# Adaptive-norm transformer block with two attention branches and top-4 mixture of experts

A Trainium2 kernel in Tile, and a series of changes to it. Each change is traced through the code, then its result is given.

The kernel modulates and normalises 256 tokens, runs a differential-attention branch and a gated linear-attention branch, merges them through `w_out`, and routes each token to four of 32 experts. The projections by `w_in`, `w_branch_a`, `w_branch_b` and `w_out` split each operand into a high and a low `F32R` part and add three matmuls in PSUM with `mm3`. SBUF holds 16 arena pieces of 8 KiB, which stream weights through `slots`, the pools `const` and `small`, and a right-hand pool that is `late` until `lctx.close()` and `mo` after it. Each expert gathers its tokens with one-hot matmuls, runs gate-up, SwiGLU and down, and adds the weighted result to `acc` or, at the end, to the `fin` banks; tokens beyond 64 go through `more` in a conditional block and tokens beyond 96 through `rest_of`. Tile's slots and semaphores order the engines, and the eight PSUM banks are divided 4, 2 and 2 among `psa`, `psb` and `psc`.

## The inputs

The reference program's inputs, by name, type and shape:

~~~text
x: float32 [1, 256, 1024]
c: float32 [1, 1024]
w_mod: float32 [1, 1024, 6144]
b_mod: float32 [1, 6144]
norm_pre_mix: float32 [1, 1024]
norm_post_mix: float32 [1, 1024]
w_in: float32 [1, 1024, 5632]
da_lambda_q1: float32 [1, 64]
da_lambda_k1: float32 [1, 64]
da_lambda_q2: float32 [1, 64]
da_lambda_k2: float32 [1, 64]
da_subln: float32 [1, 128]
hg_lb_logits: float32 [2, 512]
hg_norm: float32 [1, 128]
w_branch_a: float32 [1, 512, 1024]
w_branch_b: float32 [1, 512, 1024]
w_out: float32 [1, 1024, 1024]
norm_pre_ffn: float32 [1, 1024]
norm_post_ffn: float32 [1, 1024]
router_w: float32 [1, 1024, 32]
router_b: float32 [1, 32]
w_gate_up: float32 [1, 32, 1024, 2048]
b_gate_up: float32 [1, 32, 2048]
w_down: float32 [1, 32, 1024, 1024]
b_down: float32 [1, 32, 1024]
~~~

## The kernel

This version passes the check below. Parts that the changes do not touch are left out, as marked.

~~~python
import math
from collections import deque
from contextlib import ExitStack
import numpy as np
import concourse.bass as bass
import concourse.tile as tile
from concourse import mybir
from concourse.masks import make_identity
from concourse._compat import with_exitstack
F32 = mybir.dt.float32
F32R = mybir.dt.float32r
BF16 = mybir.dt.bfloat16
I32 = mybir.dt.int32
AF = mybir.ActivationFunctionType
ALU = mybir.AluOpType
AX = mybir.AxisListType
ET = mybir.EngineType
PSUM = bass.MemoryType.PSUM
P = 128
D = 1024
S = 256
KD = D // P
NT = S // P
NE = 32
TOPK = 4
DFF = 1024
H = 4
EPS = 1e-6
LIMIT = 7.0
ALPHA = 1.702
LAMBDA_INIT = 0.8 - 0.6 * math.exp(0.0)
CH = 64
C = 64
CA = 96
KI = 2
EB = 2
BIG = 3.0e38
NA = 16
NM = 2
LASTS = 27
NEG = float(np.finfo(np.float32).min)
@with_exitstack
def kernel_body(ctx, tc, a, out, dump=None):
    nc = tc.nc
    dump = dump or (lambda n, t: None)
    const = ctx.enter_context(tc.tile_pool(name="const", bufs=1, side="left"))
    arena = ctx.enter_context(tc.tile_pool(name="arena", bufs=1, side="left"))
    small = ctx.enter_context(tc.tile_pool(name="small", bufs=4, side="left"))
    lctx = ExitStack()
    late = lctx.enter_context(tc.tile_pool(name="late", bufs=1, side="right"))
    psa = ctx.enter_context(tc.tile_pool(name="psa", bufs=4, space=PSUM))
    psb = ctx.enter_context(tc.tile_pool(name="psb", bufs=2, space=PSUM))
    psc = ctx.enter_context(tc.tile_pool(name="psc", bufs=2, space=PSUM))
    def bank(pool, *shape):
        t = pool.tile([P, 512], F32, name="bank")
        if not shape:
            return t
        if len(shape) == 2:
            return t[:, : shape[0] * shape[1]].rearrange("p (a b) -> p a b", b=shape[1])
        return t[:, : shape[0]]
    piece = lambda i, dt=F32: (arena if i < NA else mo).tile([P, 2048], dt, name="piece", tag=f"ar{i}", bufs=1)
    held = {}
    def ar(i):
        if i not in held:
            held[i] = piece(i)
        return held[i]
    slots = deque()
    def use(*pieces):
        slots.clear()
        slots.extend(pieces)
    def chunk(src, *shape):
        v = part(spot(), 0, *shape)
        nc.sync.dma_start(v, src)
        return v
    def spot():
        slots.rotate(-1)
        return piece(slots[-1])
    def part(t, off, *shape):
        t = ar(t) if isinstance(t, int) else t
        v = t[:, off : off + int(np.prod(shape))]
        if len(shape) == 2:
            return v.rearrange("p (a b) -> p a b", b=shape[1])
        if len(shape) == 3:
            return v.rearrange("p (a b c) -> p a b c", b=shape[1], c=shape[2])
        return v
    parts = deque((11, 12, 13))
    def split(v, n, m):
        hi = late.tile([P, 2048], F32R, name="hi", bufs=3).rearrange("p (a b) -> p a b", b=m)
        nc.scalar.copy(hi, v)
        lo = piece(parts[0], F32R).rearrange("p (a b) -> p a b", b=m)
        parts.rotate(-1)
        nc.vector.tensor_tensor(lo, v, hi.bitcast(F32), ALU.subtract)
        return hi, lo
    def mm3(out, lhs, rhs, start, stop):
        (ah, al), (bh, bl) = lhs, rhs
        nc.tensor.matmul(out, ah, bh, start=start, stop=False, skip_group_check=True)
        nc.tensor.matmul(out, ah, bl, start=False, stop=False, skip_group_check=True)
        nc.tensor.matmul(out, al, bh, start=False, stop=stop, skip_group_check=True)
# ... lines 99 to 101 left out
    crow = late.tile([KD, P], F32, name="crow")
    nc.sync.dma_start(crow, as_rows(a["c"]))
    x = const.tile([P, NT, D], F32, name="x")
    nc.sync.dma_start(x, a["x"].rearrange("(t p) d -> p t d", p=P))
    vec = late.tile([P, P], F32, name="vec")
# ... lines 107 to 113 left out
    ident = const.tile([P, P], F32, name="ident")
    make_identity(nc, ident)
    mhalf = const.tile([P, 8], F32, name="mhalf")
    nc.gpsimd.memset(mhalf, -0.5)
    ones = late.tile([P, P], F32, name="ones")
    nc.gpsimd.memset(ones, 1.0)
    lower = late.tile([P, P], F32, name="lower")
    nc.gpsimd.affine_select(out=lower, in_=ones, pattern=[[1, P]], compare_op=ALU.is_gt, fill=0.0,
                            base=0, channel_multiplier=-1)
    iota = const.tile([P, S + CA], F32, name="iota")
    nc.gpsimd.iota(iota, pattern=[[1, S + CA]], base=1, channel_multiplier=0, allow_small_or_imprecise_dtypes=True)
    xn2 = const.tile([P, NT, D], F32, name="xn2")
    acc = const.tile([P, NT, D], F32, name="acc")
    gw2 = const.tile([P, KD], F32, name="gw2")
    s2 = late.tile([P, D], F32, name="s2")
    bgu = const.tile([96, 2 * DFF], BF16, name="bgu")
    sel = const.tile([96, NE], BF16, name="sel")
    cols = late.tile([P, P], F32, name="cols")
    modc = const.tile([P, 32], F32, name="modc")
    sa1 = late.tile([P, KD], F32, name="sa1")
    sa2 = const.tile([P, KD], F32, name="sa2")
    posm = const.tile([P, NT, NE], F32, name="posm")
    gates = const.tile([P, NT, NE], F32, name="gates")
    counts = const.tile([1, NE + 1], I32, name="counts")
# ... lines 138 to 142 left out
    def rot(n, *shape):
        t, off, size, bufs = {"t0": (4, 0, 512, 2), "t1": (4, 1024, 512, 2), "t2": (5, 0, 512, 2), "at": (5, 1024, 256, 2)}[n]
        turn[n] = (turn.get(n, -1) + 1) % bufs
        return part(t, off + size * turn[n], *shape)
    def rstd_of(ss, n, dim):
        v = small.tile([P, 8], F32, name="rs_v")[:, :n]
        r = small.tile([P, 8], F32, name="rs_r")[:, :n]
        nc.vector.tensor_scalar(v, ss, 1.0 / dim, EPS, ALU.mult, ALU.add)
        nc.gpsimd.tensor_tensor(r, v, mhalf[:, :n], ALU.pow)
        return r
    def square_mean(junk, v, ms):
        nc.scalar.activation(junk, v, AF.Square, scale=D**-0.5, accum_out=ms)
    def rstd_of_halves(ms):
        v = small.tile([P, 1], F32, name="rh_v")
        r = small.tile([P, 1], F32, name="rh_r")
        nc.vector.scalar_tensor_tensor(v, ms[:, 0:1], EPS, ms[:, 1:2], ALU.add, ALU.add)
        nc.gpsimd.tensor_tensor(r, v, mhalf[:, 0:1], ALU.pow)
        return r
    pt = bank(psb, KD)
    nc.tensor.transpose(pt, crow, ident[0:KD, 0:KD])
    csil = late.tile([P, KD], F32, name="csil")
    first = nc.scalar.activation(csil, pt, AF.Sigmoid)
    nc.vector.tensor_tensor(csil, pt, csil, ALU.mult)
    csx = late.tile([P, KD, 32], F32, name="csx")
# ... lines 167 to 172 left out
    ssx = late.tile([P, NT], F32, name="ssx")
# ... lines 174 to 180 left out
    def mod_loads(h):
        ws = []
        for i in range(KD // 2):
            w = part(piece(slots.popleft()), 0, 2, 2, 512)
            for m in range(2):
                nc.sync.dma_start(w[:, m], rows(a["w_mod"], 2 * P * i, 2)[:, :, 512 * (2 * m + h) : 512 * (2 * m + h + 1)])
            ws.append(w)
        return ws
    def mod_half(h, ws):
# ... lines 190 to 193 left out
        m = late.tile([P, 512], F32, name="modrow")
# ... lines 195 to 204 left out
    def transposed_cols(src, kp, pool):
        ph = bank(pool, 2, S)
        for k in range(2):
            for t in range(NT):
                nc.tensor.transpose(ph[:, k, t * P : (t + 1) * P], src[:, t, (2 * kp + k) * P : (2 * kp + k + 1) * P], ident)
        return ph
    hTh, hTl = (part(piece(i, F32R), 0, KD, S) for i in (14, 15))
    def normed(kp):
        ph = transposed_cols(xn2, kp, psc)
        f = late.tile([P, 512], F32, name="f", bufs=2).rearrange("p (k s) -> p k s", k=2)
        for i in range(2):
            ki = slice(2 * kp + i, 2 * kp + i + 1)
            nc.scalar.activation(hTh[:, 2 * kp + i], ph[:, i], AF.Identity, bias=sh1[:, ki], scale=sa1[:, ki])
            nc.vector.tensor_scalar(f[:, i], ph[:, i], sa1[:, ki], sh1[:, ki], ALU.mult, ALU.add)
        ks = slice(2 * kp, 2 * kp + 2)
        return nc.vector.tensor_tensor(hTl[:, ks], f, hTh[:, ks].bitcast(F32), ALU.subtract)
    def win_half(i, kh):
        return split(chunk(rows(a["w_in"], 512 * kh, 4)[:, :, 512 * i : 512 * (i + 1)], 4, 512), 4, 512)
    def win(i):
        return [win_half(i, kh) for kh in range(2)]
    def proj(w):
        pp = [bank(psa) for t in range(NT)]
        for kh, (wh, wl) in enumerate(w):
            for t in range(NT):
                ts = slice(t * P, (t + 1) * P)
                for k in range(4):
                    K = 4 * kh + k
                    mm3(pp[t], (hTh[:, K, ts], hTl[:, K, ts]), (wh[:, k], wl[:, k]), K == 0, K == KD - 1)
        return pp
    def proj_T(pp, kh, w):
        wh, wl = w
        for h in range(H):
            hs = slice(h * P, (h + 1) * P)
            for k in range(4):
                K = 4 * kh + k
                mm3(pp[h // 2][:, h % 2], (wh[:, k, hs], wl[:, k, hs]), (hTh[:, K], hTl[:, K]), K == 0 and h % 2 == 0, K == KD - 1)
# ... lines 241 to 257 left out
    lamv = late.tile([P, 4, 64], F32, name="lamv")
    for i, n in enumerate(("da_lambda_q1", "da_lambda_q2", "da_lambda_k1", "da_lambda_k2")):
        nc.sync.dma_start(lamv[:, i], one_row(a[n]).to_broadcast([P, 64]))
    rope = late.tile([P, 2, NT, 64], F32, name="rope")
    nc.sync.dma_start(rope[:, 0], a["rope_cos"].rearrange("(t p) d -> p t d", p=P))
    nc.sync.dma_start(rope[:, 1], a["rope_sin"].rearrange("(t p) d -> p t d", p=P))
    rw = late.tile([P, KD, NE], F32, name="rw")
    nc.sync.dma_start(rw, a["router_w"].rearrange("(k p) e -> p k e", p=P))
    rb = late.tile([P, NE], F32, name="rb")
# ... lines 267 to 282 left out
    selr = late.tile([96, NE], F32, name="selr")
# ... lines 284 to 288 left out
    def vec_sum(c0, rest):
        ga = home("s8", D)
        def step(kk):
            w = chunk(rows(a["w_mod"], kk * 2 * P, 2)[:, :, c0 : c0 + D], 2, D)
            for k in range(2):
                c = csil[:, 2 * kk + k : 2 * kk + k + 1]
                if kk + k:
                    nc.vector.scalar_tensor_tensor(ga, w[:, k], c, ga, ALU.mult, ALU.add)
                else:
                    nc.vector.tensor_scalar(ga, w[:, k], c, None, ALU.mult)
        def last():
            pc = bank(psb, KD)
            for k in range(KD):
                nc.tensor.matmul(pc[:, k : k + 1], ga[:, k * P : (k + 1) * P], ones[:, 0:1], start=True, stop=True)
            rest(pc)
        return [lambda kk=kk: step(kk) for kk in range(KD // 2)] + [last]
    def rows_of(v, pool):
        banks = [bank(pool) for n in range(2)]
        for k in range(KD):
            nc.tensor.matmul(banks[k // 4][:, k % 4 * P : (k % 4 + 1) * P], v[:, k : k + 1].to_broadcast([P, P]), ident, start=True, stop=True)
        return banks
    sh2, sc2 = modc[:, 16:24], modc[:, 24:32]
    gw1c = late.tile([P, KD], F32, name="gw1c")
    gw1 = home("s4", D)
    def shift(pc):
        nc.vector.tensor_tensor(sh2, pc, b_sh2, ALU.add)
    def scale(pc):
        nc.vector.tensor_tensor(sc2, pc, b_sc2, ALU.add)
        nc.vector.scalar_tensor_tensor(sa2, sc2, 1.0, npf, ALU.add, ALU.mult)
    def gate2(pc):
        nc.vector.tensor_tensor(gw2, pc, b_g2, ALU.add)
        nc.vector.tensor_tensor(gw2, gw2, npost2, ALU.mult)
    def gate1(pc):
        nc.vector.tensor_tensor(gw1c, pc, b_g1, ALU.add)
        nc.vector.tensor_tensor(gw1c, gw1c, npost1, ALU.mult)
        for n, pg in enumerate(rows_of(gw1c, psb)):
            nc.scalar.copy(gw1[:, 512 * n : 512 * (n + 1)], pg)
    side = deque(vec_sum(3 * D, shift) + vec_sum(4 * D, scale) + vec_sum(5 * D, gate2) + vec_sum(2 * D, gate1))
    def aside(n):
        for _ in range(min(n, len(side))):
            side.popleft()()
    lamp = late.tile([P, 2, 64], F32, name="lamp")
    nc.vector.tensor_tensor(lamp, lamv[:, 0:2], lamv[:, 2:4], ALU.mult)
    lams = late.tile([P, 4], F32, name="lams")
    nc.vector.tensor_reduce(lams[:, 0:2], lamp, AX.X, ALU.add)
    lame = late.tile([P, 4], F32, name="lame")
    nc.scalar.activation(lame[:, 0:2], lams[:, 0:2], AF.Exp)
    nlam = late.tile([P, 1], F32, name="nlam")
    nc.vector.tensor_tensor(nlam, lame[:, 1:2], lame[:, 0:1], ALU.subtract)
    nc.vector.tensor_scalar(nlam, nlam, -LAMBDA_INIT, None, ALU.add)
    subs = late.tile([P, 1], F32, name="subs")
    nc.vector.tensor_scalar(subs, cols[:, 88:89], 1.0 - LAMBDA_INIT, None, ALU.mult)
    lbm = late.tile([P, H], F32, name="lbm")
    nc.vector.tensor_tensor(lbm, cols[:, 80:84], cols[:, 84:88], ALU.max)
    lbd = late.tile([P, 2, H], F32, name="lbd")
    nc.vector.tensor_tensor(lbd[:, 0], cols[:, 80:84], lbm, ALU.subtract)
    nc.vector.tensor_tensor(lbd[:, 1], cols[:, 84:88], lbm, ALU.subtract)
    lbe = late.tile([P, 2, H], F32, name="lbe")
    nc.scalar.activation(lbe, lbd, AF.Exp)
    lb = late.tile([P, H], F32, name="lb")
    olb = late.tile([P, H], F32, name="olb")
    nc.vector.tensor_tensor(lb, lbe[:, 0], lbe[:, 1], ALU.add)
    nc.vector.reciprocal(lb, lb)
    nc.vector.tensor_tensor(lb, lb, lbe[:, 0], ALU.mult)
    nc.vector.tensor_scalar(olb, lb, -1.0, 1.0, ALU.mult, ALU.add)
# ... lines 354 to 366 left out
    nc.vector.tensor_scalar(kk_, ft, -1.0, 1.0, ALU.mult, ALU.add)
    flat = lambda t: t.rearrange("p h s -> p (h s)")
    nc.vector.tensor_tensor_scan(flat(G), flat(reset), flat(lf), 0.0, ALU.mult, ALU.add)
    eG, qt = t4("s6"), t4("s7")
    nc.scalar.activation(eG, G, AF.Exp)
    nc.vector.tensor_tensor(qt, qs, eG, ALU.mult)
    kt, kd = t4("s1"), t4("s0")
    nc.scalar.activation(kt, G, AF.Exp, scale=-1.0)
    nc.vector.tensor_tensor(kt, kk_, kt, ALU.mult)
    by_chunk = lambda t: t.rearrange("p h (n c) -> p (h n) c", c=CH)
    nc.vector.tensor_tensor(by_chunk(kd), by_chunk(G)[:, :, CH - 1 : CH].to_broadcast([P, 4 * H, CH]), by_chunk(G), ALU.subtract)
    nc.scalar.activation(kd, kd, AF.Exp)
    nc.vector.tensor_tensor(kd, kk_, kd, ALU.mult)
    def roped(i, dst):
# ... lines 381 to 411 left out
    cm = late.tile([P, P], F32, name="cm")
    nc.gpsimd.affine_select(out=cm, in_=ones, pattern=[[1, P]], compare_op=ALU.is_ge, fill=0.0, base=0, channel_multiplier=-1)
    nc.gpsimd.memset(cm[0:CH, CH:P], 0.0)
    cmask = part(5, 1536, H, P).bitcast(I32)
    nc.gpsimd.tensor_copy(cmask, cm[:, None, :].to_broadcast([P, H, P]))
    AT = home("s0", NT, H, P)
    nc.gpsimd.memset(AT, 0.0)
    for t in range(NT):
        pa = bank(psb, H, P)
        for h in range(H):
            sl = slice(t * P, (t + 1) * P)
            nc.tensor.matmul(pa[:, h], kt[:, h, sl], qt[:, h, sl], start=True, stop=True)
        nc.vector.copy_predicated(AT[:, t], cmask, pa)
# ... lines 425 to 441 left out
    for b in range(NT):
        nk = (b + 1) * P
        pb = part(2, 0, H, 2 * nk).rearrange("p h (m s) -> p h m s", m=2) if b else home("s6", H, 2 * nk).rearrange("p h (m s) -> p h m s", m=2)
        sm = late.tile([P, H, 2], F32, name=f"sm{b}")
        for hp in range(2):
            for m in range(2):
# ... lines 448 to 452 left out
                nm = small.tile([P, 2], F32, name="nm")
                nc.vector.tensor_reduce(nm, ps, AX.X, ALU.max)
                nc.vector.tensor_scalar(nm, nm, -0.125, None, ALU.mult)
                for i in range(2):
                    h = 2 * hp + i
                    nc.scalar.activation(pb[:, h, m], ps[:, i], AF.Exp, bias=nm[:, i : i + 1], scale=0.125, accum_out=sm[:, h, m : m + 1])
        ri = late.tile([P, H, 2], F32, name=f"ri{b}")
        nc.vector.reciprocal(ri, sm)
        cf = late.tile([P, H], F32, name=f"cf{b}")
        nc.vector.tensor_tensor(cf, sm[:, :, 0], ri[:, :, 1], ALU.mult)
        nc.vector.tensor_scalar(cf, cf, nlam, None, ALU.mult)
        ab = home("s5", H, nk) if b else part(3, 1536, H, nk)
        for h in range(H):
# ... lines 466 to 468 left out
    def head_rstd(src):
        sq5 = rot("t1", 512)
        ss = small.tile([P, H], F32, name="ssb")
        nc.scalar.activation(sq5, src.rearrange("p h v -> p (h v)"), AF.Square)
        nc.vector.tensor_reduce(ss, sq5.rearrange("p (h v) -> p h v", h=H), AX.X, ALU.add)
        return rstd_of(ss, H, P)
    sg = home("s2", NT, 512)
# ... lines 476 to 480 left out
    for t in range(NT):
        po = bank(psc, H, P)
        for h in range(H):
            hs = slice(h * P, (h + 1) * P)
            nc.tensor.matmul(po[:, h], AT[:, t, h], vi[:, t, hs], start=True, stop=False, skip_group_check=True)
            for n in range(2 * t, 2 * t + 2):
# ... lines 487 to 490 left out
        for h in range(H):
            hs = slice(h * P, (h + 1) * P)
            nc.vector.scalar_tensor_tensor(yb[:, t, hs], po[:, h], r[:, h : h + 1], sg[:, t, hs], ALU.mult, ALU.mult)
    siga, sigb = xn2, acc
    def gate(i, dst, n):
        for t, pp in enumerate(proj(win(i))):
            nc.scalar.activation(dst[:, t, 512 * n : 512 * (n + 1)], pp, AF.Sigmoid)
# ... lines 498 to 500 left out
    for b in range(NT):
# ... lines 502 to 511 left out
        for h in range(H):
            nc.vector.tensor_scalar(oo[:, h], po[:, h], den[b][:, h, 0:1], None, ALU.mult)
        r = head_rstd(oo)
        for h in range(H):
            nc.vector.tensor_scalar(ya[:, b, h * P : (h + 1) * P], oo[:, h], r[:, h : h + 1], None, ALU.mult)
    gate(8, siga, 1)
    aside(2)
    slots.remove(6)
    yT = []
    for src, i, scale in ((yb, 1, cols[:, 89:90]), (ya, 6, subs)):
        dst = piece(i, F32R)
        dh, dl = part(dst, 0, H, S), part(dst, 1024, H, S)
        for t in range(NT):
            ts = slice(t * P, (t + 1) * P)
            pr = bank(psb, H, P)
            for h in range(H):
                nc.tensor.transpose(pr[:, h], src[:, t, h * P : (h + 1) * P], ident)
            f = late.tile([P, 512], F32, name="f", bufs=2).rearrange("p (h s) -> p h s", h=H)
            nc.scalar.activation(f, pr, AF.Copy, scale=scale)
            nc.scalar.copy(dh[:, :, ts], f)
            nc.vector.tensor_tensor(dl[:, :, ts], f, dh[:, :, ts].bitcast(F32), ALU.subtract)
# ... lines 533 to 538 left out
    for n in range(2):
        ns = slice(512 * n, 512 * (n + 1))
        wb, wa = [split(chunk(rows(a[w], 0, 4)[:, :, ns], 4, 512), 4, 512) for w in ("w_branch_b", "w_branch_a")]
        for t in range(NT):
            ts = slice(t * P, (t + 1) * P)
            for (wh, wl), (yh, yl), sig in ((wb, yT[0], sigb), (wa, yT[1], siga)):
                pp = bank(psa)
                for h in range(H):
                    mm3(pp, (yh[:, h, ts], yl[:, h, ts]), (wh[:, h], wl[:, h]), h == 0, h == H - 1)
                nc.vector.tensor_tensor(sig[:, t, ns], pp, sig[:, t, ns], ALU.mult)
            nc.vector.tensor_tensor(siga[:, t, ns], siga[:, t, ns], sigb[:, t, ns], ALU.add)
    mg = siga
    slots.insert(2, 1)
    slots.insert(3, 6)
    mTh, mTl = hTh, hTl
    for kp in range(KD // 2):
        ph = transposed_cols(mg, kp, psa)
        ks = slice(2 * kp, 2 * kp + 2)
        nc.scalar.copy(mTh[:, ks], ph)
        nc.vector.tensor_tensor(mTl[:, ks], ph, mTh[:, ks].bitcast(F32), ALU.subtract)
    py = [[bank(psa) for n in range(2)] for t in range(NT)]
    junk = lambda: late.tile([P, 512], BF16, name="junk", bufs=2)
    my = late.tile([P, NT, 2], F32, name="my")
    for n in range(2):
        ns = slice(512 * n, 512 * (n + 1))
        wo = [split(chunk(rows(a["w_out"], 512 * kh, 4)[:, :, ns], 4, 512), 4, 512) for kh in range(2)]
        for t in range(NT):
            ts = slice(t * P, (t + 1) * P)
            for K in range(KD):
                wh, wl = wo[K // 4]
                mm3(py[t][n], (mTh[:, K, ts], mTl[:, K, ts]), (wh[:, K % 4], wl[:, K % 4]), K == 0, K == KD - 1)
            square_mean(junk(), py[t][n], my[:, t, n : n + 1])
            nc.vector.tensor_tensor(py[t][n], py[t][n], gw1[:, ns], ALU.mult)
    rwm = late.tile([P, KD, NE], F32, name="rwm")
    nc.vector.tensor_tensor(rwm, rw, sa2.unsqueeze(2).to_broadcast([P, KD, NE]), ALU.mult)
    pl = bank(psb, NE)
    for k in range(KD):
        nc.tensor.matmul(pl, sh2[:, k : k + 1].to_broadcast([P, P]), rw[:, k], start=k == 0, stop=k == KD - 1)
    nc.vector.tensor_tensor(rb, pl, rb, ALU.add)
    lg, top = const.tile([P, NT, NE], F32, name="lg"), const.tile([P, NT, 8], F32, name="top")
    mask = const.tile([P, NT, NE], F32, name="mask")
    for t in range(NT):
        r = rstd_of_halves(my[:, t])
        mx = small.tile([P, 2], F32, name="mx")
        for n in range(2):
            ns = slice(512 * n, 512 * (n + 1))
            nc.vector.scalar_tensor_tensor(x[:, t, ns], py[t][n], r, x[:, t, ns], ALU.mult, ALU.add)
            square_mean(junk(), x[:, t, ns], mx[:, n : n + 1])
        hT2 = acc[:, t].rearrange("p (k s) -> p k s", k=KD)
        for n in range(2):
            ph = bank(psc, 4, P)
            for k in range(4):
                nc.tensor.transpose(ph[:, k], x[:, t, (4 * n + k) * P : (4 * n + k + 1) * P], ident)
            (nc.vector.tensor_copy if n else nc.scalar.copy)(hT2[:, 4 * n : 4 * n + 4], ph)
        r2 = rstd_of_halves(mx)
        nc.scalar.activation(xn2[:, t], x[:, t], AF.Copy, scale=r2)
        pl = bank(psb, NE)
        for k in range(KD):
            nc.tensor.matmul(pl, hT2[:, k], rwm[:, k], start=k == 0, stop=k == KD - 1)
        nc.vector.scalar_tensor_tensor(lg[:, t], pl, r2, rb, ALU.mult, ALU.add)
        nc.vector.max(top[:, t], lg[:, t])
        nc.vector.memset(top[:, t, TOPK:8], BIG)
        rep = late.tile([P, NE], F32, name="rep", bufs=2)
        nc.vector.match_replace(rep, top[:, t], lg[:, t], -BIG)
        nc.vector.tensor_tensor(mask[:, t], rep, lg[:, t], ALU.not_equal)
    for t in range(NT):
        pr = bank(psb, NE)
        if t:
            nc.tensor.matmul(pr, ones, mask[:, 0], start=True, stop=False)
        nc.tensor.matmul(pr, lower, mask[:, t], start=t == 0, stop=True)
        nc.vector.scalar_tensor_tensor(posm[:, t], pr, 1.0, mask[:, t], ALU.add, ALU.mult)
    pr = bank(psb, NE)
    for t in range(NT):
        nc.tensor.matmul(pr, ones, mask[:, t], start=t == 0, stop=t == NT - 1)
    nc.vector.tensor_copy(counts[:, 0:NE], pr[0:1])
    nc.vector.tensor_reduce(counts[:, NE : NE + 1], pr[0:1], AX.X, ALU.max)
    def softmax():
        for t in range(NT):
            nv = small.tile([P, 1], F32, name="nv")
            nc.vector.tensor_scalar(nv, top[:, t, 0:1], -1.0, None, ALU.mult)
            ex = small.tile([P, NE], F32, name="ex", bufs=2)
            nc.scalar.activation(ex, lg[:, t], AF.Exp, bias=nv)
            nc.vector.tensor_tensor(ex, ex, mask[:, t], ALU.mult)
            gs = small.tile([P, 1], F32, name="gs")
            nc.vector.tensor_reduce(gs, ex, AX.X, ALU.add)
            nc.vector.reciprocal(gs, gs)
            nc.vector.tensor_scalar(gates[:, t], ex, gs, None, ALU.mult)
    for i, t in enumerate((14, 15, 11, 12, 13, 7)):
        slots.insert(2 + i, t)
    lctx.close()
    mo = ctx.enter_context(tc.tile_pool(name="mo", bufs=2, side="right", reuse_waits="tile"))
    for i in range(NM):
        slots.insert(8 + i, NA + i)
    nc.gpsimd.memset(acc, 0.0)
    def down_bias():
        p = spot()[0:NE]
        bdn, gT = part(p, 0, D), part(p, D, S)
        nc.sync.dma_start(bdn, a["b_down"])
        def turn():
            pg = bank(psc, S)
            for t in range(NT):
                last = nc.tensor.transpose(pg[0:NE, t * P : (t + 1) * P], gates[:, t], ident)
            nc.scalar.copy(gT, pg[0:NE])
            return last
        def add(t, n):
            ns = slice(512 * n, 512 * (n + 1))
            pc = bank(psc)
            last = nc.tensor.matmul(pc, gT[:, t * P : (t + 1) * P], bdn[:, ns], start=True, stop=True)
            nc.vector.tensor_tensor(acc[:, t, ns], acc[:, t, ns], pc, ALU.add)
            return last
        return [turn] + [lambda t=t, n=n: add(t, n) for t in range(NT) for n in range(2)]
    def onehot(e0, ne, s0, n):
        oh = mo.tile([P, NT, EB, CA], F32, name="oh")
        oh = oh.rearrange("p t e c -> p t (e c)")[:, :, : ne * n].rearrange("p t (e c) -> p t e c", c=n)
        for t in range(NT):
            nc.vector.tensor_tensor(oh[:, t], iota[:, None, s0 : s0 + n].to_broadcast([P, ne, n]),
                                    posm[:, t, e0 : e0 + ne].unsqueeze(2).to_broadcast([P, ne, n]), ALU.is_equal)
        return oh.rearrange("p t e c -> p t (e c)")
    def gather(oh, xg, kp, c0=0, c1=None, pool=psc):
        cs = slice(c0, c1 or oh.shape[2])
        ph = bank(pool, 2, cs.stop - c0)
        for j in range(2):
            k = 2 * kp + j
            for t in range(NT):
                last = nc.tensor.matmul(ph[:, j], xn2[:, t, k * P : (k + 1) * P], oh[:, t, cs], start=t == 0, stop=t == NT - 1)
        k = 2 * kp
        nc.scalar.activation(xg[:, k, cs], ph[:, 0], AF.Identity, bias=sh2[:, k : k + 1], scale=sa2[:, k : k + 1])
        nc.vector.tensor_scalar(xg[:, k + 1, cs], ph[:, 1], sa2[:, k + 1 : k + 2], sh2[:, k + 1 : k + 2], ALU.mult, ALU.add)
        return last
    def gather_batch(e0, parts=1):
        xg = mo.tile([P, KD, EB * CA], F32, name="xg")
        oh = onehot(e0, EB, 0, CA)
        n = EB * CA // parts
        return xg, [lambda kp=kp, c0=c0: gather(oh, xg, kp, c0, c0 + n) for c0 in range(0, EB * CA, n) for kp in range(KD // 2)]
    def swiglu(g, u, s):
        nc.vector.tensor_scalar(g, g, LIMIT, None, ALU.min)
        nc.scalar.activation(s, g, AF.Sigmoid, scale=ALPHA)
        nc.vector.tensor_scalar(u, u, LIMIT, -LIMIT, ALU.min, ALU.max)
        nc.vector.tensor_tensor(s, g, s, ALU.mult)
        nc.vector.scalar_tensor_tensor(s, u, 1.0, s, ALU.add, ALU.mult)
        return s
    quarter = lambda v, q: v.rearrange("p (h q c) -> p h q c", h=2, q=4)[:, :, q]
    halves = lambda v: v.rearrange("p (h c) -> p h c", h=2)
    def gate_up(e, xg, wg, cnt):
        pg, pu, po = bank(psa), bank(psa), bank(psa)
        places = [(pg, 0), (pg, C), (pu, 0), (pu, C)]
        def main(ks):
            for k in ks:
                for q, (pp, r) in enumerate(places):
                    last = nc.tensor.matmul(pp[r : r + C], xg[:, k, :C], wg[k][:, 0, 512 * q : 512 * (q + 1)],
                                            start=False, stop=k == KD - 1, skip_group_check=True)
            return last
# ... lines 691 to 707 left out
    def transposed(act, at, n):
        pt = bank(psb, n, P)
        for j in range(n):
            last = nc.tensor.transpose(pt[:, j], act[:, j * P : (j + 1) * P], ident)
        nc.scalar.copy(at, pt)
        return last
    def down(at, wd, n0=0):
        py = bank(psb)
        for kk in range(KD):
            half, j = divmod(kk, 4)
            for n in range(2):
                r = (n0 + C * n) % P
                nc.tensor.matmul(py[r : r + C], at[:, j, C * half : C * half + C], wd[kk // 2][:, kk % 2, 512 * n : 512 * (n + 1)],
                                 start=kk == 0, stop=kk == KD - 1, skip_group_check=True)
        return py
    def weigh(gd, i, t, s0):
        nc.vector.tensor_scalar(gd, iota[:, None, s0 : s0 + gd.shape[2]].to_broadcast(list(gd.shape)), posm[:, t, i : i + 1], gates[:, t, i : i + 1],
                                ALU.is_equal, ALU.mult)
    def weighted_pair(e, gt):
        gd = mo.tile([P, NT, 3, C], F32, name="gd", bufs=1)
# ... lines 728 to 730 left out
        def turn():
            pt = bank(psc, 2, S)
            for n in range(2):
                for t in range(NT):
                    last = nc.tensor.transpose(pt[:, n, t * P : (t + 1) * P], gd[:, t, n : n + 2].rearrange("p z c -> p (z c)"), ident)
            nc.scalar.copy(gt, pt)
            return last
        return turn
    def combine_pair(gt, y):
        def part(t, n):
            ns = slice(512 * n, 512 * (n + 1))
            pc = bank(psc)
            last = nc.tensor.matmul(pc, gt[:, n, t * P : (t + 1) * P], y[:, n], start=True, stop=True)
            nc.vector.tensor_tensor(acc[:, t, ns], acc[:, t, ns], pc, ALU.add)
            return last
        return [lambda t=t, n=n: part(t, n) for t in range(NT) for n in range(2)]
    def more(e, so, wd, fin=None, pt=None):
        ato = mo.tile([P, 2, P], F32, name="ato", bufs=1)
        transposed(so, ato, 2)
        gdo = mo.tile([P, NT, 4, 32], F32, name="gdo", bufs=1)
        pt = bank(psc, S) if fin is None else pt[:, :S]
        for t in range(NT):
            weigh(gdo[:, t], e, t, C)
            nc.tensor.transpose(pt[:, t * P : (t + 1) * P], gdo[:, t].rearrange("p z c -> p (z c)"), ident)
        gto = mo.tile([P, S], F32, name="gto", bufs=1)
        nc.scalar.copy(gto, pt)
        py = bank(psb)
        for kk in range(KD):
            q, j = divmod(kk, 2)
            for c in range(4):
                nc.tensor.matmul(py[32 * c : 32 * c + 32, 0:256], ato[:, j, 32 * q : 32 * q + 32], wd[kk // 2][:, kk % 2, 256 * c : 256 * (c + 1)],
                                 start=kk == 0, stop=kk == KD - 1, skip_group_check=True)
        yo = mo.tile([P, 256], F32, name="yo", tag="gdo", bufs=1)
        nc.scalar.copy(yo, py[:, 0:256])
        for c in range(4):
            sums = lambda pc, t, first: nc.tensor.matmul(pc, gto[32 * c : 32 * c + 32, t * P : (t + 1) * P], yo[32 * c : 32 * c + 32],
                                                         start=first, stop=True, skip_group_check=True)
            if fin is not None:
                for t in range(NT):
                    sums(fin[t][c // 2][:, c % 2 * 256 : (c % 2 + 1) * 256], t, False)
                continue
            pc = bank((psc, psb)[c % 2], NT, 256)
            for t in range(NT):
                sums(pc[:, t], t, True)
            cs = slice(256 * c, 256 * (c + 1))
            nc.vector.tensor_tensor(acc[:, :, cs], acc[:, :, cs], pc, ALU.add)
    def rest_of(e, s0, fin, pp):
        xr = mo.tile([P, KD, EB * CA], F32, name="xg")
        oh = onehot(e, 1, s0, P)
        for kp in range(KD // 2):
            gather(oh, xr, kp, pool=psb)
        wg = [chunk(rows(a["w_gate_up"][e], P * k, 1), 1, 2 * DFF) for k in range(KD)]
        wd = [chunk(rows(a["w_down"][e], 2 * P * i, 2), 2, D) for i in range(4)]
        p = spot()
        at, gt, s = part(p, 0, 2, 4, P), part(p, 2 * 4 * P, S), part(p, 2 * 4 * P + S, 512)
        for h in range(2):
            for i in range(2):
                ns = slice(1024 * i + 512 * h, 1024 * i + 512 * h + 512)
                nc.tensor.matmul(pp[i], sel[:, e : e + 1].to_broadcast([96, P]), bgu[:, ns], start=True, stop=False)
                for k in range(KD):
                    nc.tensor.matmul(pp[i], xr[:, k, :P], wg[k][:, 0, ns], start=False, stop=k == KD - 1)
            transposed(swiglu(*pp, s), at[:, h], 4)
        gd = mo.tile([P, NT, 3, C], F32, name="gd", bufs=1)
# ... lines 794 to 799 left out
        for n in range(2):
            ns = slice(512 * n, 512 * (n + 1))
            py = bank(psb)
            for kk in range(KD):
                nc.tensor.matmul(py, at[:, kk // 4, kk % 4], wd[kk // 2][:, kk % 2, ns], start=kk == 0, stop=kk == KD - 1)
            nc.scalar.copy(s, py)
            for t in range(NT):
                nc.tensor.matmul(fin[t][n], gt[:, t * P : (t + 1) * P], s, start=False, stop=True, skip_group_check=True)
    def rare(fin, spare):
        for _ in range(4):
            slots.pop()
        engines = [ET.PE, ET.Activation, ET.DVE, ET.SP]
        with tc.If(nc.values_load(counts[0:1, NE : NE + 1], engines=engines, min_val=0, max_val=S) > CA):
            for e in range(NE):
                cnt = nc.values_load(counts[0:1, e : e + 1], engines=engines, min_val=0, max_val=S)
                with tc.If(cnt > CA):
                    rest_of(e, CA, fin, spare)
                    with tc.If(cnt > CA + P):
                        rest_of(e, CA + P, fin, spare)
    xg, first = gather_batch(0, EB)
    for g in first[: KD // 2]:
        g()
    softmax()
    pend = None
    for e in range(NE):
        j = e % EB
        cnt = nc.values_load(counts[0:1, e : e + 1], engines=[ET.PE, ET.Activation, ET.DVE], min_val=0, max_val=S)
        wg = [chunk(rows(a["w_gate_up"][e], P * k, 1), 1, 2 * DFF) for k in range(KD)]
        if e == LASTS:
            w2 = part(piece(slots.popleft()), 0, 2, 512)
            for n, pr in enumerate(rows_of(gw2, psc)):
                nc.scalar.copy(w2[:, n], pr)
        pg, pu, po, last = gate_up(e, xg[:, :, j * CA : (j + 1) * CA], wg, cnt)
        act = swiglu(pg, pu, mo.tile([P, 512], F32, name="s", bufs=1))
        if j == 0:
            fill = combine_pair(*pend) if pend is not None else []
            gt = mo.tile([P, 2, S], F32, name="gt", bufs=1)
            fill.insert(2, weighted_pair(e, gt))
            y = mo.tile([P, 2, 512], F32, name="y", bufs=1)
            if e == 0:
                fill += first[KD // 2 :]
            xgn, todo = gather_batch(e + EB) if e + EB < NE else (None, [])
            fill += todo[:1]
        elif e < NE - 1:
            fill = todo[1:] + (down_bias() if e == LASTS else [])
        else:
            fin = [[bank(psc), bank(psc)], [bank(psa), bank(psa)]]
            def before(t, n):
                return nc.tensor.matmul(fin[t][n], ident, acc[:, t, 512 * n : 512 * (n + 1)], start=True, stop=False, skip_group_check=True)
            fill = [lambda t=t, n=n: before(t, n) for t in range(NT) for n in range(2)]
        down_loads = lambda: [chunk(rows(a["w_down"][e], 2 * P * i, 2), 2, D) for i in range(4)]
        at = mo.tile([P, 4, P], F32, name="actT", bufs=1)
        so = mo.tile([P, 256], F32, name="so", bufs=1)
        def act_more():
            with tc.If(cnt > C):
                swiglu(po[:, 0:256], po[:, 256:512], so)
        if e == NE - 1:
            wd = down_loads()
# ... lines 858 to 868 left out
        else:
            spare = [bank(psa), bank(psa)]
            rare(fin, spare)
        py = down(at, wd, C * j)
        for n in range(2):
            r = (C * j + C * n) % P
            nc.scalar.copy(y[r : r + C, n], py[r : r + C])
        with tc.If(cnt > C):
            more(e, so, wd, *((fin, spare[0]) if e == NE - 1 else ()))
        if j == EB - 1:
            xg, pend = xgn, (gt, y)
# ... lines 880 to 883 left out
    for t in range(NT):
        sq = mo.tile([P, 512], BF16, name="fsq", tag="oh")
        ss = small.tile([P, 2], F32, name="fss")
        for n in range(2):
            square_mean(sq, fin[t][n], ss[:, n : n + 1])
            nc.vector.tensor_tensor(acc[:, t, 512 * n : 512 * (n + 1)], fin[t][n], w2[:, n], ALU.mult)
        r = rstd_of_halves(ss)
        for n in range(2):
            ns = slice(512 * n, 512 * (n + 1))
            nc.vector.scalar_tensor_tensor(x[:, t, ns], acc[:, t, ns], r, x[:, t, ns], ALU.mult, ALU.add)
            nc.sync.dma_start(out[t * P : (t + 1) * P, ns], x[:, t, ns])
def _rope_tables():
    pos = np.arange(S, dtype=np.float32)
    inv = np.float32(10000.0) ** (-np.arange(0, 64, 2, dtype=np.float32) / np.float32(64))
    ang = (pos[:, None] * inv[None, :].astype(np.float32)).astype(np.float32)
    cos, sin = np.cos(ang).astype(np.float32), np.sin(ang).astype(np.float32)
    return np.concatenate([cos, cos], axis=1), np.concatenate([-sin, sin], axis=1)
_SHAPES = {
    "x": (S, D), "c": (D,), "w_mod": (D, 6 * D), "b_mod": (6 * D,), "norm_pre_mix": (D,), "norm_post_mix": (D,),
    "w_in": (D, 5632), "da_lambda_q1": (64,), "da_lambda_k1": (64,), "da_lambda_q2": (64,), "da_lambda_k2": (64,),
    "da_subln": (128,), "hg_lb_logits": (D,), "hg_norm": (128,), "w_branch_a": (512, D), "w_branch_b": (512, D),
    "w_out": (D, D), "norm_pre_ffn": (D,), "norm_post_ffn": (D,), "router_w": (D, NE), "router_b": (NE,),
    "w_gate_up": (NE, D, 2 * DFF), "b_gate_up": (NE, 2 * DFF), "w_down": (NE, DFF, D), "b_down": (NE, D),
}
def kernel(**inputs):
# ... lines 909 to 915 left out
    for n, v in host.items():
        arrays[f"in_{n}_dram"] = v
        args[n] = nc.dram_tensor(f"in_{n}_dram", v.shape, mybir.dt.from_np(v.dtype), kind="ExternalInput").ap()
    out = nc.dram_tensor("out_0_dram", (S, D), F32, kind="ExternalOutput").ap()
# ... lines 920 to 924 left out
~~~

## The check

Each version is built for the chip and then run in the instruction-level simulator with its race detector on. The run must end, and the outputs must be finite and agree with the reference within bounds. A version can fail by a data race (a PSUM bank conflict among them), a semaphore race, a deadlock, NaN or inf, wrong values, a read of memory that it has not written, or a refusal by the build. The simulator fills memory that was never written with NaN and refuses most reads of bytes that still belong to an earlier tile. Tile gives a tile its slot at its first write; tiles of one tag take their slots in the order in which the code first writes them, while other ready work may be reordered; a deadlock over slots is found when the kernel is built.

## Change 1, to the kernel above

~~~diff
--- before.py
+++ after.py
@@ -557,50 +557,61 @@
         nc.scalar.copy(mTh[:, ks], ph)
         nc.vector.tensor_tensor(mTl[:, ks], ph, mTh[:, ks].bitcast(F32), ALU.subtract)
     py = [[bank(psa) for n in range(2)] for t in range(NT)]
-    junk = lambda: late.tile([P, 512], BF16, name="junk", bufs=2)
-    my = late.tile([P, NT, 2], F32, name="my")
     for n in range(2):
-        ns = slice(512 * n, 512 * (n + 1))
-        wo = [split(chunk(rows(a["w_out"], 512 * kh, 4)[:, :, ns], 4, 512), 4, 512) for kh in range(2)]
+        wo = [split(chunk(rows(a["w_out"], 512 * kh, 4)[:, :, 512 * n : 512 * (n + 1)], 4, 512), 4, 512) for kh in range(2)]
         for t in range(NT):
             ts = slice(t * P, (t + 1) * P)
             for K in range(KD):
                 wh, wl = wo[K // 4]
                 mm3(py[t][n], (mTh[:, K, ts], mTl[:, K, ts]), (wh[:, K % 4], wl[:, K % 4]), K == 0, K == KD - 1)
-            square_mean(junk(), py[t][n], my[:, t, n : n + 1])
-            nc.vector.tensor_tensor(py[t][n], py[t][n], gw1[:, ns], ALU.mult)
     rwm = late.tile([P, KD, NE], F32, name="rwm")
     nc.vector.tensor_tensor(rwm, rw, sa2.unsqueeze(2).to_broadcast([P, KD, NE]), ALU.mult)
     pl = bank(psb, NE)
     for k in range(KD):
         nc.tensor.matmul(pl, sh2[:, k : k + 1].to_broadcast([P, P]), rw[:, k], start=k == 0, stop=k == KD - 1)
     nc.vector.tensor_tensor(rb, pl, rb, ALU.add)
-    lg, top = const.tile([P, NT, NE], F32, name="lg"), const.tile([P, NT, 8], F32, name="top")
-    mask = const.tile([P, NT, NE], F32, name="mask")
+    junk = lambda: late.tile([P, 512], BF16, name="junk", bufs=2)
+    mask = late.tile([P, NT, NE], F32, name="mask")
     for t in range(NT):
-        r = rstd_of_halves(my[:, t])
-        mx = small.tile([P, 2], F32, name="mx")
+        ss2 = small.tile([P, 2], F32, name="ss2")
+        sx = small.tile([P, 2], F32, name="sx")
+        yz = [late.tile([P, 512], F32, name="f", bufs=2) for n in range(2)]
+        for n in range(2):
+            square_mean(junk(), py[t][n], ss2[:, n : n + 1])
+            nc.vector.tensor_tensor(yz[n], py[t][n], gw1[:, 512 * n : 512 * (n + 1)], ALU.mult)
+        r = rstd_of_halves(ss2)
         for n in range(2):
             ns = slice(512 * n, 512 * (n + 1))
-            nc.vector.scalar_tensor_tensor(x[:, t, ns], py[t][n], r, x[:, t, ns], ALU.mult, ALU.add)
-            square_mean(junk(), x[:, t, ns], mx[:, n : n + 1])
+            nc.vector.scalar_tensor_tensor(x[:, t, ns], yz[n], r, x[:, t, ns], ALU.mult, ALU.add)
+            square_mean(junk(), x[:, t, ns], sx[:, n : n + 1])
         hT2 = acc[:, t].rearrange("p (k s) -> p k s", k=KD)
         for n in range(2):
             ph = bank(psc, 4, P)
             for k in range(4):
                 nc.tensor.transpose(ph[:, k], x[:, t, (4 * n + k) * P : (4 * n + k + 1) * P], ident)
             (nc.vector.tensor_copy if n else nc.scalar.copy)(hT2[:, 4 * n : 4 * n + 4], ph)
-        r2 = rstd_of_halves(mx)
-        nc.scalar.activation(xn2[:, t], x[:, t], AF.Copy, scale=r2)
+        r2 = rstd_of_halves(sx)
+        nc.vector.tensor_scalar(xn2[:, t], x[:, t], r2, None, ALU.mult)
         pl = bank(psb, NE)
         for k in range(KD):
             nc.tensor.matmul(pl, hT2[:, k], rwm[:, k], start=k == 0, stop=k == KD - 1)
-        nc.vector.scalar_tensor_tensor(lg[:, t], pl, r2, rb, ALU.mult, ALU.add)
-        nc.vector.max(top[:, t], lg[:, t])
-        nc.vector.memset(top[:, t, TOPK:8], BIG)
-        rep = late.tile([P, NE], F32, name="rep", bufs=2)
-        nc.vector.match_replace(rep, top[:, t], lg[:, t], -BIG)
-        nc.vector.tensor_tensor(mask[:, t], rep, lg[:, t], ALU.not_equal)
+        lg = late.tile([P, NE], F32, name=f"lg{t}")
+        nc.vector.scalar_tensor_tensor(lg, pl, r2, rb, ALU.mult, ALU.add)
+        top = late.tile([P, 8], F32, name=f"top{t}")
+        nc.vector.max(top, lg)
+        nv = late.tile([P, 1], F32, name=f"nv{t}")
+        nc.vector.tensor_scalar(nv, top[:, 0:1], -1.0, None, ALU.mult)
+        nc.vector.memset(top[:, TOPK:8], BIG)
+        rep = late.tile([P, NE], F32, name=f"rep{t}")
+        nc.vector.match_replace(rep, top, lg, -BIG)
+        nc.vector.tensor_tensor(mask[:, t], rep, lg, ALU.not_equal)
+        ex = late.tile([P, NE], F32, name=f"ex{t}")
+        nc.scalar.activation(ex, lg, AF.Exp, bias=nv)
+        nc.vector.tensor_tensor(ex, ex, mask[:, t], ALU.mult)
+        gs = late.tile([P, 1], F32, name=f"gs{t}")
+        nc.vector.tensor_reduce(gs, ex, AX.X, ALU.add)
+        nc.vector.reciprocal(gs, gs)
+        nc.vector.tensor_scalar(gates[:, t], ex, gs, None, ALU.mult)
     for t in range(NT):
         pr = bank(psb, NE)
         if t:
@@ -612,17 +623,6 @@
         nc.tensor.matmul(pr, ones, mask[:, t], start=t == 0, stop=t == NT - 1)
     nc.vector.tensor_copy(counts[:, 0:NE], pr[0:1])
     nc.vector.tensor_reduce(counts[:, NE : NE + 1], pr[0:1], AX.X, ALU.max)
-    def softmax():
-        for t in range(NT):
-            nv = small.tile([P, 1], F32, name="nv")
-            nc.vector.tensor_scalar(nv, top[:, t, 0:1], -1.0, None, ALU.mult)
-            ex = small.tile([P, NE], F32, name="ex", bufs=2)
-            nc.scalar.activation(ex, lg[:, t], AF.Exp, bias=nv)
-            nc.vector.tensor_tensor(ex, ex, mask[:, t], ALU.mult)
-            gs = small.tile([P, 1], F32, name="gs")
-            nc.vector.tensor_reduce(gs, ex, AX.X, ALU.add)
-            nc.vector.reciprocal(gs, gs)
-            nc.vector.tensor_scalar(gates[:, t], ex, gs, None, ALU.mult)
     for i, t in enumerate((14, 15, 11, 12, 13, 7)):
         slots.insert(2 + i, t)
     lctx.close()
@@ -819,7 +819,6 @@
     xg, first = gather_batch(0, EB)
     for g in first[: KD // 2]:
         g()
-    softmax()
     pend = None
     for e in range(NE):
         j = e % EB
~~~

The change moves the mean square and the `gw1` product of `py` into the token loop through `yz` tiles tagged `f`, and computes the gates there from `late` tiles instead of in `softmax()`. Two things are to be checked: whether the two slots of `f` hold both `yz` tiles until their last reads, and whether every access to `mask`, `lg` and `top` comes before `lctx.close()`.

Each `t` makes two tiles of `f`. Their first writes are `nc.vector.tensor_tensor(yz[n], py[t][n], gw1[:, 512 * n : 512 * (n + 1)], ALU.mult)` for n = 0 and 1, and each is read once, by `nc.vector.scalar_tensor_tensor(x[:, t, ns], yz[n], r, x[:, t, ns], ALU.mult, ALU.add)`. Between them `rstd_of_halves(ss2)` takes only `small` tiles. Two of two slots are live. The writes of t = 1 wait for releases that depend on the products and `x` updates of t = 0, and none of those needs a further slot of `f`, so both tiles last to their reads without a circle.

`lg` and `top` carry one name per `t`, and their readers, from `nc.vector.max(top, lg)` to the `AF.Exp` activation, all stand in the token loop. `mask` is read there, by the `lower` and `ones` matmuls and by the write of `posm`. All of these precede `lctx.close()`. Of the routing results, `weigh` and `down_bias` later read `posm` and `gates`, both `const` tiles, and the call of `softmax()` is gone. No printed line reads a late tile after its pool closes.

Verdict: it passes the check.

Result: the version passed the check.

## Change 2, on top of change 1

~~~diff
--- before.py
+++ after.py
@@ -557,8 +557,11 @@
         nc.scalar.copy(mTh[:, ks], ph)
         nc.vector.tensor_tensor(mTl[:, ks], ph, mTh[:, ks].bitcast(F32), ALU.subtract)
     py = [[bank(psa) for n in range(2)] for t in range(NT)]
+    junk = lambda: late.tile([P, 512], BF16, name="junk", bufs=2)
+    my = late.tile([P, NT, 2], F32, name="my")
     for n in range(2):
-        wo = [split(chunk(rows(a["w_out"], 512 * kh, 4)[:, :, 512 * n : 512 * (n + 1)], 4, 512), 4, 512) for kh in range(2)]
+        ns = slice(512 * n, 512 * (n + 1))
+        wo = [split(chunk(rows(a["w_out"], 512 * kh, 4)[:, :, ns], 4, 512), 4, 512) for kh in range(2)]
         for t in range(NT):
             ts = slice(t * P, (t + 1) * P)
             for K in range(KD):
@@ -760,7 +763,7 @@
             for c in range(4):
                 nc.tensor.matmul(py[32 * c : 32 * c + 32, 0:256], ato[:, j, 32 * q : 32 * q + 32], wd[kk // 2][:, kk % 2, 256 * c : 256 * (c + 1)],
                                  start=kk == 0, stop=kk == KD - 1, skip_group_check=True)
-        yo = mo.tile([P, 256], F32, name="yo", tag="gdo", bufs=1)
+        yo = mo.tile([P, 256], F32, name="yo", bufs=1)
         nc.scalar.copy(yo, py[:, 0:256])
         for c in range(4):
             sums = lambda pc, t, first: nc.tensor.matmul(pc, gto[32 * c : 32 * c + 32, t * P : (t + 1) * P], yo[32 * c : 32 * c + 32],
~~~

The change defines `junk`, `my` and a named slice `ns` before and in the `w_out` loop, and gives `yo` its own slot instead of one under the tag `gdo`. Two things are to be checked: whether `my`, which no printed line writes or reads, leaves the build and slot allocation sound, and whether the pool `mo` has room for a separate `yo` slot.

The token loop writes its mean squares to `ss2[:, n : n + 1]`, and `rstd_of_halves(ss2)` reads them. `my = late.tile([P, NT, 2], F32, name="my")` names a tile that no printed line writes or reads. A slot is given at the first write, so `my` asks for none, holds none and makes no other tag wait. The early `junk` is rebound to the same expression before `square_mean(junk(), ...)` calls it. `ns` spells the same columns, `512 * n` to `512 * (n + 1)`, and the token loop sets it again before its own use. The `w_out` loads and the slot order are unchanged.

By the printed tiles, `arena`, `const` and `small` take 131,072 + 31,552 + 1,152 = 163,776 bytes a partition. Of the about 212,800 usable ones that leaves `mo` about 49,000. Its two pieces, two `oh` and two `xg` take 31,744; `s`, `gd`, `gt`, `y` and `actT` 11,776; `so`, `ato`, `gdo` and `gto` 4,096. `yo` brings 47,616 to 48,640, which fits. `yo` is written by `nc.scalar.copy(yo, py[:, 0:256])` and read by `sums` in one block, so its one slot serves expert after expert.

Verdict: it passes the check.

Result: the version passed the check.

## Change 3, on top of change 1

~~~diff
--- before.py
+++ after.py
@@ -752,7 +752,7 @@
         for t in range(NT):
             weigh(gdo[:, t], e, t, C)
             nc.tensor.transpose(pt[:, t * P : (t + 1) * P], gdo[:, t].rearrange("p z c -> p (z c)"), ident)
-        gto = mo.tile([P, S], F32, name="gto", bufs=1)
+        gto = mo.tile([P, S], F32, name="gto", tag="so", bufs=1)
         nc.scalar.copy(gto, pt)
         py = bank(psb)
         for kk in range(KD):
@@ -760,7 +760,7 @@
             for c in range(4):
                 nc.tensor.matmul(py[32 * c : 32 * c + 32, 0:256], ato[:, j, 32 * q : 32 * q + 32], wd[kk // 2][:, kk % 2, 256 * c : 256 * (c + 1)],
                                  start=kk == 0, stop=kk == KD - 1, skip_group_check=True)
-        yo = mo.tile([P, 256], F32, name="yo", tag="gdo", bufs=1)
+        yo = mo.tile([P, 256], F32, name="yo", bufs=1)
         nc.scalar.copy(yo, py[:, 0:256])
         for c in range(4):
             sums = lambda pc, t, first: nc.tensor.matmul(pc, gto[32 * c : 32 * c + 32, t * P : (t + 1) * P], yo[32 * c : 32 * c + 32],
~~~

The change places `gto` under the tag `so`, which has one slot, and gives `yo` its own slot instead of one under the tag `gdo`. Two things are to be checked: whether `so` can release its slot inside the conditional block of `more` before `gto` is first written there, and whether the last read of `gto` by `sums` precedes the next expert's write of `so`.

`so` is created outside any conditional. Its first write is `swiglu(po[:, 0:256], po[:, 256:512], so)` in the `tc.If(cnt > C)` of `act_more`, which takes the tag's one slot. Its reader is `transposed(so, ato, 2)`, in the second `tc.If(cnt > C)`, around `more`. A release depends on all accessors, and these lie in two blocks, so the release of `so` stands outside the second. A conditional block is scheduled as one unit, with nothing from outside interleaved.

In that second block `nc.scalar.copy(gto, pt)` is the first write of `gto`: one slot, one held, none free. The copy waits for the release of `so`, the release waits for the block to end, and the block cannot end without the copy. The circle closes when the kernel is built, whatever the counts. The bytes of `so` are dead after its two transposes, so the slot accounting breaks and no data would.

The reads of `gto` by `sums` stand in the same block, and the next `so` is a later first write of the tag, which would wait for them. That order is sound but never reached.

Verdict: it deadlocks.

Result: the version deadlocked.

~~~text
DeadlockException: Deadlock detected!
Tile gto_2311 (needed by I-2312, InstTensorCopy from kernel.py::756) is waiting for a slot of tag 'so' of pool 'mo' (bufs=1); all of that tag's slots are held by so_2218.
If the tiles on a line above must be live at the same time, raise bufs= for their tag or give some of them another tag.
  line 919, in kernel: with _tile.TileContext(nc) as tc:
~~~

## Change 4, to the kernel above

~~~diff
--- before.py
+++ after.py
@@ -752,7 +752,7 @@
         for t in range(NT):
             weigh(gdo[:, t], e, t, C)
             nc.tensor.transpose(pt[:, t * P : (t + 1) * P], gdo[:, t].rearrange("p z c -> p (z c)"), ident)
-        gto = mo.tile([P, S], F32, name="gto", bufs=1)
+        gto = mo.tile([P, S], F32, name="gto", tag="so", bufs=1)
         nc.scalar.copy(gto, pt)
         py = bank(psb)
         for kk in range(KD):
@@ -760,7 +760,7 @@
             for c in range(4):
                 nc.tensor.matmul(py[32 * c : 32 * c + 32, 0:256], ato[:, j, 32 * q : 32 * q + 32], wd[kk // 2][:, kk % 2, 256 * c : 256 * (c + 1)],
                                  start=kk == 0, stop=kk == KD - 1, skip_group_check=True)
-        yo = mo.tile([P, 256], F32, name="yo", tag="gdo", bufs=1)
+        yo = mo.tile([P, 256], F32, name="yo", bufs=1)
         nc.scalar.copy(yo, py[:, 0:256])
         for c in range(4):
             sums = lambda pc, t, first: nc.tensor.matmul(pc, gto[32 * c : 32 * c + 32, t * P : (t + 1) * P], yo[32 * c : 32 * c + 32],
~~~

The change lets `gto` share the single slot of the tag `so` and takes `yo` out of the tag `gdo` into a slot of its own. Two things are to be checked: whether the next expert's write of `so` waits for the last read of `gto` by `sums`, and whether the slot of `so` is free for `gto` at its first write inside the conditional block of `more`.

`sums` reads `gto[32 * c : 32 * c + 32, t * P : (t + 1) * P]` for c = 0 to 3 inside `more`. The next expert's `swiglu(po[:, 0:256], po[:, 256:512], so)` is a later first write under the same tag. With `bufs=1` it can take the slot only after the release of `gto`, which follows all eight of those matmuls. This place holds.

The slot's state at `nc.scalar.copy(gto, pt)` is decided earlier in the same expert. There `so` took the only slot when `act_more` wrote it, inside its own `tc.If(cnt > C)`. The transposes of `transposed(so, ato, 2)` read it inside another `tc.If(cnt > C)`, the one that holds `more`. With accessors in two blocks, its release belongs to neither and can come only after the second, since a block is scheduled whole. But the copy into `gto` lies within that second block and needs the slot. So the copy waits for the release of `so`, the release for the end of the block, and the end for the copy. With one slot held and none free, scheduling cannot go on, and the build refuses the kernel.

Verdict: it deadlocks.

Result: the version deadlocked.

~~~text
DeadlockException: Deadlock detected!
Tile gto_2304 (needed by I-2305, InstTensorCopy from kernel.py::756) is waiting for a slot of tag 'so' of pool 'mo' (bufs=1); all of that tag's slots are held by so_2211.
If the tiles on a line above must be live at the same time, raise bufs= for their tag or give some of them another tag.
  line 920, in kernel: with _tile.TileContext(nc) as tc:
~~~
